# Two-layer hybrid block: spatial gating, windowed attention, delta rule, gated FFN

A Trainium2 kernel in Tile, and a series of changes to it. Each change is traced through the code, then its result is given.

For each of two layers the kernel projects a normalised 512-token input, runs a spatial gating unit, a windowed attention and a two-group gated delta rule, merges the three through sigmoid gates, and follows with a gated feed-forward. Weights stream through `wload`, which splits each into a high and a low part, so every large product is three matmuls accumulated in a PSUM bank of tag `mm`; smaller products use tag `mx`. Most activations are 2048-byte-per-partition tiles of the pool `pages`, with `rot` slots and the scoped pools `dw` and `ffn` beside it, and the residual lives in the DRAM tile `xscr`. The scheduler derives all semaphores from the recorded reads and writes of each tile and returns a slot once every accessor of its tile is done.

## The inputs

The reference program's inputs, by name, type and shape:

~~~text
x: float32 [1, 512, 1024]
positions: int32 [1, 512]
attn_norm: float32 [2, 1024]
w_in: float32 [2, 1024, 6920]
sgu_ln_g: float32 [2, 512]
sgu_ln_b: float32 [2, 512]
sgu_w: float32 [2, 4, 128, 128]
sgu_b: float32 [2, 4, 128]
attn_sinks: float32 [2, 8]
dn_conv_w: float32 [2, 4, 1536]
dn_a_log: float32 [2, 4]
dn_dt_bias: float32 [2, 4]
dn_norm: float32 [2, 128]
w_branch: float32 [2, 3, 512, 1024]
w_out: float32 [2, 1024, 1024]
ffn_norm: float32 [2, 1024]
w_gate_up: float32 [2, 1024, 5632]
w_down: float32 [2, 2816, 1024]
final_norm: float32 [1024]
~~~

## The kernel

This version passes the check below.

~~~python
import math
from contextlib import ExitStack
import numpy as np
import concourse.bass as bass
import concourse.tile as tile
from concourse import mybir
from concourse._compat import with_exitstack
F32 = mybir.dt.float32
F32R = mybir.dt.float32r
I32 = mybir.dt.int32
AF = mybir.ActivationFunctionType
ALU = mybir.AluOpType
PE = mybir.EngineType.PE
AX = mybir.AxisListType
P = 128
T = 512
NCH = T // P
D = 1024
KT = D // P
DEPTH = 2
FF = 2816
KF = FF // P
EPS = 1e-6
HEAD_PERM = [0, 4, 1, 5, 2, 6, 3, 7]
LEVELS = [16, 32]
CI_QKV, CI_U, CI_Q, CI_V, CI_Z, CI_G = 0, 12, 16, 20, 24, 28
N_CI = 52
N_PAGES = 37
N_ROT = 8
N_PG2 = 12
def f32_bits(v, bits):
    m, e = math.frexp(v)
    return math.ldexp(round(m * (1 << bits)), e - bits)
@with_exitstack
def hybrid_kernel(ctx, tc, x0, pos, wi, wkv, wb, wo, wg, wd, gn, convw, lng, lnb, sguw, sgub,
                  sinks, alog, dtb, dnn, out, depth=DEPTH, dbg=None):
    nc = tc.nc
    PSUM = bass.MemoryType.PSUM
    dbg = dbg or {}
    const = ctx.enter_context(tc.tile_pool(name="const", bufs=1))
    lay = ctx.enter_context(tc.tile_pool(name="lay", bufs=1))
    base = ctx.enter_context(tc.tile_pool(name="base", bufs=1))
    wst = ctx.enter_context(tc.tile_pool(name="wst", bufs=3))
    psum = ctx.enter_context(tc.tile_pool(name="psum", bufs=4, space=PSUM))
    dram = ctx.enter_context(tc.tile_pool(name="dram", bufs=1, space=bass.MemoryType.DRAM))
    pages = ctx.enter_context(tc.tile_pool(name="pages", bufs=N_PAGES))
    uid = [0]
    def nm(s):
        uid[0] += 1
        return f"{s}_{uid[0]}"
    def pgf(shape, name):
        return pages.tile(shape, F32, tag="pg", name=nm(name))
    def rot(name):
        return base.tile([P, T], F32, tag="rot", name=nm(name), bufs=N_ROT)
    def pgr(name):
        return pages.tile([P, T], F32R, tag="pg", name=nm(name))
    def mm_bank():
        return psum.tile([P, 512], F32, tag="mm", name=nm("mm"))
    def mx_bank():
        return psum.tile([P, 512], F32, tag="mx", name=nm("mx"))
    def cst(shape, name, dt=F32):
        return const.tile(shape, dt, name=name, tag=name)
    ones = cst([P, P], "ones")
    nc.gpsimd.memset(ones, 1.0)
    def tri(name, pattern, base_, cm, cmp):
        t = cst([P, P], name)
        nc.gpsimd.affine_select(t, ones, pattern=pattern, compare_op=cmp, fill=0.0, base=base_,
                                channel_multiplier=cm)
        return t
    ident = tri("ident", [[1, P]], 0, -1, ALU.is_equal)
    tri_le = tri("tri_le", [[1, P]], 0, -1, ALU.is_ge)
    tri_gt = tri("tri_gt", [[-1, P]], 0, 1, ALU.is_gt)
    blk = {}
    for b in (16, 32, 64):
        t = cst([P, P], f"blk{b}")
        v = t.rearrange("p (n b) -> p n b", b=b)
        nc.gpsimd.affine_select(v, ones.rearrange("p (n b) -> p n b", b=b), pattern=[[-b, P // b], [0, b]],
                                compare_op=ALU.is_ge, fill=0.0, base=0, channel_multiplier=1)
        nc.gpsimd.affine_select(v, v, pattern=[[b, P // b], [0, b]],
                                compare_op=ALU.is_ge, fill=0.0, base=b - 1, channel_multiplier=-1)
        blk[b] = t
    lm = {}
    for b in LEVELS:
        t = cst([P, P], f"lm{b}")
        nc.gpsimd.tensor_tensor(t, blk[2 * b], blk[b], ALU.subtract)
        nc.gpsimd.tensor_tensor(t, t, tri_le, ALU.mult)
        lm[b] = t
    amask = cst([P, 2, P], "amask")
    zer = cst([P, P], "zer")
    nc.gpsimd.memset(zer, 0.0)
    nc.gpsimd.affine_select(amask[:, 0, :], zer, pattern=[[1, P]], compare_op=ALU.is_gt, fill=-1e30, base=0,
                            channel_multiplier=-1)
    nc.gpsimd.affine_select(amask[:, 1, :], zer, pattern=[[-1, P]], compare_op=ALU.is_ge, fill=-1e30, base=0,
                            channel_multiplier=1)
    half = cst([P, 16], "half")
    nc.vector.memset(half, 0.5)
    nhalf = cst([P, 16], "nhalf")
    nc.vector.memset(nhalf, -0.5)
    cosT = cst([P, NCH, 8], "cosT")
    sinT = cst([P, NCH, 8], "sinT")
    def rope_tables():
        with tc.tile_pool(name="rope", bufs=1) as rp:
            pi32 = rp.tile([P, NCH], I32, name="pi32")
            nc.sync.dma_start(pi32, pos)
            pf = rp.tile([P, NCH], F32, name="pf")
            nc.vector.tensor_copy(pf, pi32)
            inv = rp.tile([P, NCH, 8], F32, name="inv")
            for j in range(8):
                nc.vector.memset(inv[:, :, j:j + 1], float(np.float32(500000.0) ** np.float32(-(2 * j) / 16.0)))
            ang = rp.tile([P, NCH, 8], F32, name="ang")
            nc.vector.tensor_tensor(ang, inv, pf.unsqueeze(2).broadcast_to([P, NCH, 8]), ALU.mult)
            magic = 12582912.0
            n = rp.tile([P, NCH, 8], F32, name="n")
            nh = rp.tile([P, NCH, 8], F32, name="nh")
            nc.vector.tensor_scalar(n, ang, 1.0 / (2 * math.pi), magic, ALU.mult, ALU.add)
            nc.vector.tensor_scalar(n, n, magic, None, ALU.subtract)
            nc.vector.tensor_scalar(nh, n, 1.0 / 4096, magic, ALU.mult, ALU.add)
            nc.vector.tensor_scalar(nh, nh, magic, 4096.0, ALU.subtract, ALU.mult)
            nc.vector.tensor_tensor(n, n, nh, ALU.subtract)
            c1 = f32_bits(2 * math.pi, 12)
            c2 = f32_bits(2 * math.pi - c1, 12)
            c3 = 2 * math.pi - c1 - c2
            for c in (c1, c2, c3):
                for m in (nh, n):
                    nc.vector.scalar_tensor_tensor(ang, m, -c, ang, ALU.mult, ALU.add)
            lim = float(np.nextafter(np.float32(math.pi), np.float32(0)))
            nc.vector.tensor_scalar(ang, ang, lim, -lim, ALU.min, ALU.max)
            nc.scalar.activation(sinT, ang, AF.Sin)
            w = rp.tile([P, NCH, 8], F32, name="w")
            nc.vector.tensor_scalar(ang, ang, math.pi / 2, None, ALU.add)
            nc.vector.tensor_scalar(w, ang, math.pi, -2 * math.pi, ALU.is_gt, ALU.mult)
            nc.vector.tensor_tensor(ang, ang, w, ALU.add)
            nc.vector.tensor_scalar(ang, ang, lim, -lim, ALU.min, ALU.max)
            nc.scalar.activation(cosT, ang, AF.Sin)
    def wload(src, n=1024):
        st = wst.tile([P, 1024], F32, tag="st", name=nm("st"))
        hi = wst.tile([P, 1024], F32R, tag="wh", name=nm("wh"))
        lo = wst.tile([P, 1024], F32R, tag="wl", name=nm("wl"))
        nc.sync.dma_start(st[:, :n], src)
        nc.scalar.copy(hi[:, :n], st[:, :n])
        nc.vector.tensor_tensor(lo[:, :n], st[:, :n], hi[:, :n].bitcast(F32), ALU.subtract)
        return hi, lo
    def fm_acc(ps, w, off, xs, first, last):
        wh, wl = w
        for i, (xh, xl) in enumerate(xs):
            sl = slice(off + i * P, off + (i + 1) * P)
            nc.tensor.matmul(ps, lhsT=wh[:, sl], rhs=xh, start=first and i == 0, stop=False)
            nc.tensor.matmul(ps, lhsT=wh[:, sl], rhs=xl, start=False, stop=False)
            nc.tensor.matmul(ps, lhsT=wl[:, sl], rhs=xh, start=False, stop=last and i == len(xs) - 1)
    def fm_tile(src, xs):
        ps = mm_bank()
        fm_acc(ps, wload(src), 0, xs, True, True)
        return ps
    def tm_group(srcs, width, xs):
        banks = [mm_bank() for _ in range(NCH)]
        for j, src in enumerate(srcs):
            wh, wl = wload(src, 2 * width)
            for c in range(NCH):
                tk = slice(c * P, (c + 1) * P)
                for kk in range(2):
                    xh, xl = xs[2 * j + kk]
                    sl = slice(kk * width, (kk + 1) * width)
                    o = banks[c][:, :width]
                    nc.tensor.matmul(o, lhsT=xh[:, tk], rhs=wh[:, sl], start=j == 0 and kk == 0, stop=False)
                    nc.tensor.matmul(o, lhsT=xh[:, tk], rhs=wl[:, sl], start=False, stop=False)
                    nc.tensor.matmul(o, lhsT=xl[:, tk], rhs=wh[:, sl], start=False, stop=j == 3 and kk == 1)
        return banks
    gnt = cst([P, 2 * DEPTH + 1, KT], "gnt")
    nc.sync.dma_start(gnt, gn)
    def split_hl(k):
        return (base.tile([P, T], F32R, tag=f"hH{k}", name=nm("hH")),
                base.tile([P, T], F32R, tag=f"hL{k}", name=nm("hL")))
    class Norm:
        def __init__(self, gi, final=False):
            self.gi = gi
            self.final = final
            self.acc = rot("sqacc")
            self.xs = []
        def add(self, k, xt):
            g = gnt[:, self.gi, k:k + 1]
            if not self.final:
                xh, xl = split_hl(k)
                nc.scalar.activation(xh, xt, AF.Copy, scale=g)
                nc.vector.scalar_tensor_tensor(xl, xt, g, xh.bitcast(F32), ALU.mult, ALU.subtract)
                self.xs.append((xh, xl))
            if k == 0:
                nc.scalar.activation(self.acc, xt, AF.Square)
            else:
                sq = rot("sq")
                nc.scalar.activation(sq, xt, AF.Square)
                nc.gpsimd.tensor_tensor(self.acc, self.acc, sq, ALU.add)
        def finish(self):
            ps = mx_bank()
            for c in range(NCH):
                nc.tensor.matmul(ps[:, c:c + 1], lhsT=self.acc[:, c * P:(c + 1) * P], rhs=ones[:, 0:1],
                                 start=True, stop=True)
            ms = base.tile([P, NCH], F32, tag="ms", name=nm("ms"), bufs=2)
            nc.vector.tensor_scalar(ms, ps[:, :NCH], 1.0 / D, EPS, ALU.mult, ALU.add)
            self.rst = base.tile([P, NCH], F32, tag="rst", name=nm("rst"), bufs=2)
            nc.gpsimd.tensor_tensor(self.rst, ms, nhalf[:, :NCH], ALU.pow)
            dg = rot("dg")
            nc.vector.tensor_tensor(dg.rearrange("p (c t) -> p c t", c=NCH),
                                    ident.unsqueeze(1).broadcast_to([P, NCH, P]),
                                    self.rst.unsqueeze(2).broadcast_to([P, NCH, P]), ALU.mult)
            pr = mx_bank()
            nc.tensor.matmul(pr, lhsT=ones, rhs=dg, start=True, stop=True)
            self.rep = base.tile([P, T], F32, tag="rep", name=nm("rep"))
            nc.vector.tensor_copy(self.rep, pr)
    xscr = dram.tile([KT, P, T], F32, name="xscr")
    def dump(name, ap):
        if name in dbg:
            nc.sync.dma_start(dbg[name], ap)
    def layer(l, norm):
        xs = norm.xs
        rst, rep = norm.rst, norm.rep
        def lp(shape, name, src, pool=lay):
            t = pool.tile(shape, F32, tag=name, name=nm(name))
            nc.sync.dma_start(t, src)
            return t
        cw = lp([P, 12, 4], "cw", convw[l])
        snk = lp([P, 8], "snk", sinks[l])
        al = lp([P, 4], "al", alog[l])
        db = lp([P, 4], "db", dtb[l])
        dn = lp([P, P], "dn", dnn[l])
        wsT = lp([P, 4, P], "wsT", sguw[l])
        bsr = lp([P, 4, P], "bsr", sgub[l])
        nc.gpsimd.tensor_tensor(wsT, wsT, tri_le.unsqueeze(1).broadcast_to([P, 4, P]), ALU.mult)
        nsnk = lay.tile([P, 8], F32, tag="nsnk", name=nm("nsnk"))
        nc.vector.tensor_scalar(nsnk, snk, -1.0, None, ALU.mult)
        rst8 = lay.tile([P, NCH], F32, tag="rst8", name=nm("rst8"))
        nc.vector.tensor_scalar(rst8, rst, 0.125, None, ALU.mult)
        def br_tiles():
            return [pgr("brH") for i in range(4)], [pgr("brL") for i in range(4)]
        kraw = pgf([P, NCH, P], "kraw")
        ba = lay.tile([P, NCH, 8], F32, tag="ba", name=nm("ba"))
        banks = tm_group([wkv[l, j] for j in range(4)], 264, xs)
        vt = pgf([P, NCH, P], "vt")
        for c in range(NCH):
            r = rst[:, c:c + 1]
            nc.scalar.activation(kraw[:, c, :], banks[c][:, 0:128], AF.Copy, scale=r)
            nc.scalar.activation(vt[:, c, :], banks[c][:, 128:256], AF.Copy, scale=r)
            nc.vector.tensor_scalar(ba[:, c, :], banks[c][:, 256:264], r, None, ALU.mult)
        def small(name, n=16, bufs=1):
            return lay.tile([P, n], F32, tag=name, name=nm(name), bufs=bufs)
        def v44(t):
            return t.rearrange("p (c h) -> p c h", h=4)
        bet = small("bet")
        nc.vector.tensor_scalar(v44(bet), ba[:, :, 0:4], -1.0, 80.0, ALU.mult, ALU.min)
        nc.scalar.activation(bet, bet, AF.Exp)
        nc.vector.tensor_scalar(bet, bet, 1.0, None, ALU.add)
        nc.vector.reciprocal(bet, bet)
        sx = small("sx")
        nc.vector.tensor_tensor(v44(sx), ba[:, :, 4:8], db.unsqueeze(1).broadcast_to([P, NCH, 4]), ALU.add)
        se = small("se")
        nc.vector.scalar_tensor_tensor(se, sx, -1.0, sx, ALU.mult, ALU.min)
        nc.scalar.activation(se, se, AF.Exp)
        sz = small("sz")
        nc.vector.tensor_scalar(sz, se, 2.0, None, ALU.add)
        nc.vector.reciprocal(sz, sz)
        nc.vector.tensor_tensor(sz, sz, se, ALU.mult)
        sz2 = small("sz2")
        nc.vector.tensor_tensor(sz2, sz, sz, ALU.mult)
        spl = small("spl")
        nc.vector.tensor_scalar(spl, sz2, 1.0 / 17, None, ALU.mult)
        for kk in (15, 13, 11, 9, 7, 5, 3):
            nc.vector.scalar_tensor_tensor(spl, spl, 1.0 / kk, sz2, ALU.add, ALU.mult)
        nc.vector.scalar_tensor_tensor(spl, spl, 1.0, sz, ALU.add, ALU.mult)
        nc.vector.tensor_scalar(sx, sx, 0.0, None, ALU.max)
        nc.vector.scalar_tensor_tensor(spl, spl, 2.0, sx, ALU.mult, ALU.add)
        ea = small("ea", 4)
        nc.scalar.activation(ea, al, AF.Exp)
        nc.vector.tensor_scalar(ea, ea, -1.0, None, ALU.mult)
        gg = small("gg")
        nc.vector.tensor_tensor(v44(gg), v44(spl), ea.unsqueeze(1).broadcast_to([P, NCH, 4]), ALU.mult)
        pg = mx_bank()
        for i, lt in enumerate((tri_le, tri_gt, ones)):
            nc.tensor.matmul(pg[:, 16 * i:16 * i + 16], lhsT=lt, rhs=gg, start=True, stop=True)
        ex = small("ex", 48)
        nc.scalar.activation(ex, pg[:, :48], AF.Exp)
        egc, ekd, ecd = ex[:, 0:16], ex[:, 16:32], ex[:, 32:48]
        negc = small("negc")
        nc.vector.tensor_scalar(negc, egc, -1.0, None, ALU.mult)
        dump("gg", gg)
        dump("ex", ex)
        dump("bet", bet)
        zg = [pgf([P, T], "zg") for c in range(NCH)]
        def dn_proj(gi):
            qk, vv = [], []
            for hl in range(2):
                h = 2 * gi + hl
                t2 = [pgf([P, T], "dk"), pgf([P, T], "dq")]
                tv = pgf([P, T], "dv")
                for which, dst in ((1, t2[0]), (0, t2[1]), (2, tv)):
                    ti = which * 4 + h
                    ps = fm_tile(wi[l, CI_QKV + ti], xs)
                    pre = rot("pre")
                    nc.vector.tensor_tensor(pre, ps, rep, ALU.mult)
                    cv = rot("cv")
                    nc.vector.tensor_scalar(cv, pre, cw[:, ti, 3:4], None, ALU.mult)
                    for i in (2, 1, 0):
                        n = 3 - i
                        nc.vector.scalar_tensor_tensor(cv[:, n:], pre[:, :T - n], cw[:, ti, i:i + 1], cv[:, n:],
                                                       ALU.mult, ALU.add)
                    nc.scalar.activation(dst, cv, AF.Silu)
                qk.append(t2)
                vv.append(tv)
            return qk, vv
        def dn_group(gi, qk, vv, wk):
            hs = [2 * gi, 2 * gi + 1]
            def wt(shape, name, bufs=1):
                return wk.tile(shape, F32, tag=name, name=nm(name), bufs=bufs)
            def h2(t):
                return t[:, :256].rearrange("p (h i) -> p h i", h=2)
            def bc(m):
                return m.unsqueeze(1).broadcast_to([P, 2, P])
            def colb(t, i):
                return t[:, i:i + 2].unsqueeze(2).broadcast_to([P, 2, P])
            blkscr = dram.tile([8, 16 * 1032], F32, name=nm("blkscr"), tag=f"blkscr{gi}")
            las, kns, fqs = [], [], []
            for c in range(NCH):
                tk = slice(c * P, (c + 1) * P)
                col = [4 * c + h for h in hs]
                pt = mx_bank()
                pq = mx_bank()
                for hl in range(2):
                    nc.tensor.transpose(pt[:, hl * P:(hl + 1) * P], qk[hl][0][:, tk], ident)
                    nc.tensor.transpose(pt[:, 256 + hl * P:256 + (hl + 1) * P], vv[hl][:, tk], ident)
                    nc.tensor.transpose(pq[:, hl * P:(hl + 1) * P], qk[hl][1][:, tk], ident)
                ss = wt([P, 4], "ss", 4)
                jk = wt([P, P], "ojk", 2)
                for hl in range(2):
                    nc.scalar.activation(jk, pt[:, hl * P:(hl + 1) * P], AF.Square, accum_out=ss[:, hl:hl + 1])
                    nc.scalar.activation(jk, pq[:, hl * P:(hl + 1) * P], AF.Square, accum_out=ss[:, 2 + hl:3 + hl])
                nc.vector.tensor_scalar(ss, ss, EPS, None, ALU.add)
                nk = wt([P, 2], "nk", 2)
                nc.gpsimd.tensor_tensor(nk, ss[:, 0:2], half[:, :2], ALU.pow)
                sj = wt([P, 2], "sj", 2)
                nc.vector.reciprocal(sj, ss[:, 0:2])
                nc.vector.tensor_tensor(sj, sj, bet[:, col[0]:col[0] + 2], ALU.mult)
                kds = wt([P, 2], "kds", 2)
                nc.vector.tensor_tensor(kds, sj, ekd[:, col[0]:col[0] + 2], ALU.mult)
                fqs.append(ss)
                kn = pgf([P, 2, 2, P], "kn")
                nc.vector.tensor_tensor(kn[:, 0], pt[:, 0:256].rearrange("p (h d) -> p h d", h=2), colb(kds, 0), ALU.mult)
                nc.vector.tensor_tensor(kn[:, 1], pt[:, 256:512].rearrange("p (h d) -> p h d", h=2), colb(nk, 0), ALU.mult)
                kns.append(kn)
                lg = wt([P, 2, P], "lg", 1)
                pe_ = mx_bank()
                for hl in range(2):
                    nc.gpsimd.tensor_scalar(lg[:, hl, :], tri_gt, gg[:, col[hl]:col[hl] + 1], 1.0, ALU.mult, ALU.mult)
                    nc.tensor.matmul(pe_[:, hl * P:(hl + 1) * P], lhsT=lg[:, hl, :], rhs=tri_le, start=True, stop=True)
                dc = wt([P, 2, P], "dc", 2)
                nc.scalar.activation(dc, h2(pe_), AF.Exp)
                nc.gpsimd.tensor_tensor(dc, dc, bc(tri_le), ALU.mult)
                pgm = mx_bank()
                la = pgf([P, 2, 2, P], "la")
                for hl in range(2):
                    o = pgm[:, hl * 256:(hl + 1) * 256].rearrange("p (a i) -> p a i", a=2)
                    for a in range(2):
                        nc.tensor.matmul(o[:, a, :], lhsT=qk[hl][0][:, tk], rhs=qk[hl][a][:, tk],
                                         start=True, stop=True)
                    nc.vector.scalar_tensor_tensor(la[:, hl], o, sj[:, hl:hl + 1], bc(dc[:, hl, :]),
                                                   ALU.mult, ALU.mult)
                las.append(la)
                nc.gpsimd.dma_start(blkscr[2 * c:2 * c + 2, :P * P].rearrange("h (j i) -> j h i", i=P), la[:, :, 0, :])
            nx = wt([64, 16, 16], "nx")
            nc.gpsimd.dma_start(nx, blkscr.rearrange("m (n r) -> m n r", r=2064)[:, :, 0:2048]
                                .rearrange("m n (j x) -> (m n) j x", x=P)[:, :, 0:16])
            nc.vector.tensor_scalar(nx, nx, -1.0, None, ALU.mult)
            tb = wt([64, 16, 16], "tb")
            nc.gpsimd.memset(tb, 0.0)
            nc.gpsimd.memset(tb.rearrange("p a b -> p (a b)")[:, 0:256:17], 1.0)
            prd = wt([64, 240], "prd")
            for i in range(1, 16):
                v = prd[:, :i * i].rearrange("p (c k) -> p c k", k=i)
                nc.vector.tensor_tensor(v, tb[:, 0:i, 0:i].rearrange("p k c -> p c k"),
                                        nx[:, 0:i, i].unsqueeze(1).broadcast_to([64, i, i]), ALU.mult)
                nc.vector.tensor_reduce(tb[:, i, 0:i], v, axis=AX.X, op=ALU.add)
            ub = wt([64, 16, 16], "ub")
            nc.vector.tensor_copy(ub, tb.rearrange("p i c -> p c i"))
            tcol = []
            for t, n_ in ((tb, "t"), (ub, "u")):
                sc_ = dram.tile([64, 256], F32, name=nm("sc" + n_), tag=f"sc{n_}{gi}")
                nc.gpsimd.dma_start(sc_, t.rearrange("p a b -> p (a b)"))
                cc = wt([P, 8, 16], n_ + "c")
                nc.gpsimd.dma_start(cc, sc_.rearrange("(m n) (i c) -> (n i) m c", n=8, c=16))
                tcol.append(cc)
            S = None
            for c in range(NCH):
                tk = slice(c * P, (c + 1) * P)
                col = [4 * c + h for h in hs]
                la, kn = las[c], kns[c]
                def expand(cc, name):
                    t = wt([P, 2, P], name, 2)
                    for hl in range(2):
                        nc.gpsimd.tensor_tensor(t[:, hl].rearrange("p (n b) -> p n b", b=16),
                                                cc[:, 2 * c + hl, :].unsqueeze(1).broadcast_to([P, 8, 16]),
                                                blk[16].rearrange("p (n b) -> p n b", b=16), ALU.mult)
                    return t
                Tm = expand(tcol[0], "Tm")
                U = expand(tcol[1], "U")
                for b in (16, 32):
                    bm = wt([P, 2, P], "bm", 2)
                    nc.gpsimd.tensor_tensor(bm, la[:, :, 0, :], bc(lm[b]), ALU.mult)
                    py = mx_bank()
                    for hl in range(2):
                        nc.tensor.matmul(py[:, hl * P:(hl + 1) * P], lhsT=bm[:, hl, :], rhs=Tm[:, hl, :],
                                         start=True, stop=True)
                    ys = wt([P, 2, P], "ys", 2)
                    nc.scalar.copy(ys, h2(py))
                    pz = mx_bank()
                    if b == 16:
                        for hl in range(2):
                            nc.tensor.matmul(pz[:, hl * P:(hl + 1) * P], lhsT=U[:, hl, :], rhs=ys[:, hl, :],
                                             start=True, stop=True)
                        nc.vector.tensor_tensor(Tm, Tm, h2(pz), ALU.subtract)
                        U = wt([P, 2, P], "U", 2)
                        for hl in range(2):
                            nc.vector.transpose(U[:, hl, :], Tm[:, hl, :])
                    else:
                        for hl in range(2):
                            nc.tensor.matmul(pz[:, hl * P:(hl + 1) * P], lhsT=ys[:, hl, :], rhs=U[:, hl, :],
                                             start=True, stop=True)
                            nc.tensor.matmul(pz[0:64, 256 + hl * 64:256 + (hl + 1) * 64], lhsT=U[0:64, hl, 0:64],
                                             rhs=ys[0:64, hl, 0:64], start=True, stop=True)
                        nc.vector.tensor_tensor(Tm[0:64, :, 0:64], Tm[0:64, :, 0:64],
                                                pz[0:64, 256:384].rearrange("p (h i) -> p h i", h=2), ALU.subtract)
                        nc.vector.tensor_tensor(U, U, h2(pz), ALU.subtract)
                py = mx_bank()
                for hl in range(2):
                    nc.tensor.matmul(py[64:128, hl * 64:(hl + 1) * 64], lhsT=la[0:64, hl, 0, 64:128],
                                     rhs=Tm[0:64, hl, 0:64], start=True, stop=True)
                ys = wt([P, 2, P], "ys", 2)
                nc.scalar.copy(ys[64:128, :, 0:64], py[64:128, 0:128].rearrange("p (h i) -> p h i", h=2))
                pz = mx_bank()
                for hl in range(2):
                    nc.tensor.matmul(pz[0:64, hl * 64:(hl + 1) * 64], lhsT=ys[64:128, hl, 0:64],
                                     rhs=U[64:128, hl, 64:128], start=True, stop=True)
                nc.vector.tensor_scalar(U[0:64, :, 64:128], pz[0:64, 0:128].rearrange("p (h i) -> p h i", h=2),
                                        -1.0, None, ALU.mult)
                if c == 0 and gi == 0:
                    dump("U", U)
                    dump("la", la)
                if c > 0:
                    pk = mx_bank()
                    x_ = wt([P, 2, P], "x")
                    for hl in range(2):
                        nc.tensor.matmul(pk[:, hl * P:(hl + 1) * P], lhsT=qk[hl][0][:, tk], rhs=S[:, hl, :],
                                         start=True, stop=True)
                    for hl in range(2):
                        nc.vector.scalar_tensor_tensor(x_[:, hl, :], pk[:, hl * P:(hl + 1) * P],
                                                       negc[:, col[hl]:col[hl] + 1], kn[:, 1, hl, :],
                                                       ALU.mult, ALU.add)
                else:
                    x_ = kn[:, 1]
                pY = mx_bank()
                for hl in range(2):
                    nc.tensor.matmul(pY[:, hl * P:(hl + 1) * P], lhsT=U[:, hl, :], rhs=x_[:, hl, :],
                                     start=True, stop=True)
                y = wt([P, 2, P], "y", 1)
                nc.scalar.copy(y, h2(pY))
                Sp = S
                if c < NCH - 1:
                    pS = mx_bank()
                    for hl in range(2):
                        nc.tensor.matmul(pS[:, hl * P:(hl + 1) * P], lhsT=kn[:, 0, hl, :], rhs=y[:, hl, :],
                                         start=True, stop=True)
                    Sn = wt([P, 2, P], "S", 2)
                    if c == 0:
                        nc.vector.tensor_copy(Sn, h2(pS))
                    else:
                        for hl in range(2):
                            nc.vector.scalar_tensor_tensor(Sn[:, hl, :], S[:, hl, :], ecd[:, col[hl]:col[hl] + 1],
                                                           pS[:, hl * P:(hl + 1) * P], ALU.mult, ALU.add)
                    S = Sn
                o_ = wt([P, 2, P], "o", 2)
                if c > 0:
                    pq = mx_bank()
                    for hl in range(2):
                        nc.tensor.matmul(pq[:, hl * P:(hl + 1) * P], lhsT=qk[hl][1][:, tk], rhs=Sp[:, hl, :],
                                         start=True, stop=True)
                    nc.vector.tensor_tensor(o_, h2(pq), colb(egc, col[0]), ALU.mult)
                pa = mx_bank()
                for hl in range(2):
                    nc.tensor.matmul(pa[:, hl * P:(hl + 1) * P], lhsT=la[:, hl, 1, :], rhs=y[:, hl, :],
                                     start=True, stop=True)
                if c > 0:
                    nc.vector.tensor_tensor(o_, h2(pa), o_, ALU.add)
                else:
                    nc.scalar.copy(o_, h2(pa))
                ms = wt([P, 2], "oms", 2)
                jk = wt([P, P], "ojk", 2)
                for hl in range(2):
                    nc.scalar.activation(jk, o_[:, hl, :], AF.Square, accum_out=ms[:, hl:hl + 1])
                f = wt([P, 2], "of", 2)
                nc.vector.tensor_scalar(ms, ms, 1.0 / P, None, ALU.mult)
                nc.vector.scalar_tensor_tensor(f, fqs[c][:, 2:4], P * EPS, ms, ALU.mult, ALU.add)
                nc.gpsimd.tensor_tensor(f, f, nhalf[:, :2], ALU.pow)
                for hl in range(2):
                    zh = zg[c][:, hs[hl] * P:(hs[hl] + 1) * P]
                    nc.vector.scalar_tensor_tensor(zh, o_[:, hl, :], f[:, hl:hl + 1], zh, ALU.mult, ALU.mult)
        def sgu(aH, aL):
            lg_ = pgf([P, T], "lng")
            lb_ = pgf([P, T], "lnb")
            nc.sync.dma_start(lg_, lng[l])
            nc.sync.dma_start(lb_, lnb[l])
            banks = tm_group([wi[l, CI_V + j] for j in range(4)], 512, xs)
            vns = []
            for c in range(NCH):
                gv = pgf([P, T], "gv")
                nc.scalar.activation(gv, banks[c], AF.Gelu_apprx_tanh, scale=rst[:, c:c + 1])
                vns.append(gv)
            us = []
            for m in range(4):
                ps = fm_tile(wi[l, CI_U + m], xs)
                u = pgf([P, T], "u")
                nc.vector.tensor_tensor(u, ps, rep, ALU.mult)
                nc.scalar.activation(u, u, AF.Gelu_apprx_tanh)
                us.append(u)
            for c in range(NCH):
                gv = vns[c]
                st6 = lay.tile([P, 6], F32, tag="st6", name=nm("st6"), bufs=2)
                nc.vector.bn_stats(st6, gv)
                mv = lay.tile([P, 2], F32, tag="mv", name=nm("mv"), bufs=2)
                nc.vector.bn_aggr(mv, st6)
                rs = lay.tile([P, 1], F32, tag="rs", name=nm("rs"), bufs=2)
                nc.vector.tensor_scalar(rs, mv[:, 1:2], EPS, None, ALU.add)
                nc.gpsimd.tensor_tensor(rs, rs, nhalf[:, 0:1], ALU.pow)
                nc.vector.tensor_scalar(gv, gv, mv[:, 0:1], rs, ALU.subtract, ALU.mult)
                nc.gpsimd.tensor_tensor(gv, gv, lg_, ALU.mult)
                nc.gpsimd.tensor_tensor(gv, gv, lb_, ALU.add)
                pm = mx_bank()
                for g in range(4):
                    nc.tensor.matmul(pm[:, g * P:(g + 1) * P], lhsT=gv[:, g * P:(g + 1) * P], rhs=wsT[:, g, :],
                                     start=True, stop=True)
                mx = rot("mxd").rearrange("p (g t) -> p g t", g=4)
                nc.vector.tensor_tensor(mx, pm.rearrange("p (g t) -> p g t", g=4), bsr, ALU.add)
                tk = slice(c * P, (c + 1) * P)
                for g in range(4):
                    nc.gpsimd.tensor_tensor(mx[:, g, :], mx[:, g, :], us[g][:, tk], ALU.mult)
                    nc.scalar.copy(aH[g][:, tk], mx[:, g, :])
                    nc.vector.tensor_tensor(aL[g][:, tk], mx[:, g, :], aH[g][:, tk].bitcast(F32), ALU.subtract)
        def attention(get_br):
            banks = tm_group([wi[l, CI_Q + j] for j in range(4)], 512, xs)
            qks = []
            for c in range(NCH):
                qk = pgf([P, 8, 64], "aq")
                nc.scalar.activation(qk.rearrange("p h d -> p (h d)"), banks[c], AF.Copy,
                                     scale=rst8[:, c:c + 1])
                qks.append(qk)
            kT = pgf([P, NCH, P], "kT")
            bH = bL = None
            def rope(t, c, nh):
                x4 = t[:, :, 0:16].rearrange("p h (a d) -> p h a d", a=2)
                ra = lay.tile([P, 8, 2, 8], F32, tag="ra", name=nm("ra"))[:, :nh]
                rb = lay.tile([P, 8, 2, 8], F32, tag="rb", name=nm("rb"))[:, :nh]
                for a in range(2):
                    nc.gpsimd.tensor_tensor(ra[:, :, a, :], x4[:, :, a, :],
                                            cosT[:, c, :].unsqueeze(1).broadcast_to([P, nh, 8]), ALU.mult)
                    nc.gpsimd.tensor_tensor(rb[:, :, a, :], x4[:, :, a, :],
                                            sinT[:, c, :].unsqueeze(1).broadcast_to([P, nh, 8]), ALU.mult)
                nc.gpsimd.tensor_tensor(x4[:, :, 0, :], ra[:, :, 0, :], rb[:, :, 1, :], ALU.subtract)
                nc.gpsimd.tensor_tensor(x4[:, :, 1, :], ra[:, :, 1, :], rb[:, :, 0, :], ALU.add)
            for c in range(NCH):
                qk = qks[c]
                rope(qk, c, 8)
                rope(kraw[:, c, :].rearrange("p (h d) -> p h d", h=2), c, 2)
                pq = mx_bank()
                pk = mx_bank()
                for j in range(4):
                    nc.tensor.transpose(pq[:, j * P:(j + 1) * P],
                                        qk[:, 2 * j:2 * j + 2, :].rearrange("p h d -> p (h d)"), ident)
                nc.tensor.transpose(pk[:, :P], kraw[:, c, :], ident)
                qT = pgf([P, 4, P], "qT")
                nc.scalar.copy(qT, pq.rearrange("p (j t) -> p j t", j=4))
                nc.scalar.copy(kT[:, c, :], pk[:, :P])
                c0 = max(c - 1, 0)
                nb = c - c0 + 1
                w = nb * P
                den = lay.tile([P, 8], F32, tag="den", name=nm("den"), bufs=2)
                PT = []
                for j in range(4):
                    pl = mx_bank()
                    mxv = lay.tile([P, 2], F32, tag="mxv", name=nm("mxv"), bufs=2)
                    pr = pgf([P, 2, 256], "pr")
                    for a in range(2):
                        rows = slice(a * 64, (a + 1) * 64)
                        o = pl[:, a * 256:a * 256 + w]
                        nc.tensor.matmul(o.rearrange("p (b t) -> p b t", t=P), lhsT=qT[rows, j, :],
                                         rhs=kT[rows, c0:c + 1, :], start=True, stop=True)
                        nc.vector.tensor_tensor_reduce(pr[:, a, :w], o,
                                                       amask[:, 2 - nb:, :].rearrange("p b t -> p (b t)"),
                                                       1.0, -3e38, ALU.add, ALU.max, accum_out=mxv[:, a:a + 1])
                    ng = lay.tile([P, 2], F32, tag="ng", name=nm("ng"), bufs=2)
                    nc.vector.scalar_tensor_tensor(ng, mxv, -1.0, nsnk[:, 2 * j:2 * j + 2], ALU.mult, ALU.min)
                    es = lay.tile([P, 2], F32, tag="es", name=nm("es"), bufs=2)
                    rsum = lay.tile([P, 2], F32, tag="rsum", name=nm("rsum"), bufs=2)
                    nc.vector.tensor_tensor(es, ng, nsnk[:, 2 * j:2 * j + 2], ALU.subtract)
                    nc.scalar.activation(es, es, AF.Exp)
                    for a in range(2):
                        nc.scalar.activation(pr[:, a, :w], pr[:, a, :w], AF.Exp, bias=ng[:, a:a + 1],
                                             accum_out=rsum[:, a:a + 1])
                    nc.vector.tensor_tensor(den[:, 2 * j:2 * j + 2], rsum, es, ALU.add)
                    pp = mx_bank()
                    for a in range(2):
                        for bb in range(nb):
                            i = a * nb + bb
                            nc.tensor.transpose(pp[:, i * P:(i + 1) * P], pr[:, a, bb * P:(bb + 1) * P], ident)
                    pT = pgf([P, 4, P], "pT")
                    nc.scalar.copy(pT[:, :2 * nb, :], pp[:, :2 * w].rearrange("p (i t) -> p i t", t=P))
                    PT.append(pT)
                nc.vector.reciprocal(den, den)
                po = mx_bank()
                with tc.manual_schedule(engines={PE}):
                    for j in range(4):
                        for a in range(2):
                            i = 2 * j + a
                            for bb in range(nb):
                                nc.tensor.matmul(po[:, i * 64:(i + 1) * 64], lhsT=PT[j][:, a * nb + bb, :],
                                                 rhs=vt[:, c0 + bb, a * 64:(a + 1) * 64],
                                                 start=bb == 0, stop=bb == nb - 1)
                ob = pgf([P, 8, 64], "ob")
                nc.vector.tensor_tensor(ob, po.rearrange("p (h d) -> p h d", h=8),
                                        den.unsqueeze(2).broadcast_to([P, 8, 64]), ALU.mult)
                if bH is None:
                    bH, bL = get_br()
                to_branch([ob.rearrange("p h d -> p (h d)")[:, i * P:(i + 1) * P] for i in range(4)], bH, bL, c)
        def to_branch(srcs, bH, bL, c):
            tk = slice(c * P, (c + 1) * P)
            pt = mx_bank()
            for i, s in enumerate(srcs):
                nc.tensor.transpose(pt[:, i * P:(i + 1) * P], s, ident)
            for i in range(len(srcs)):
                nc.scalar.copy(bH[i][:, tk], pt[:, i * P:(i + 1) * P])
                nc.vector.tensor_tensor(bL[i][:, tk], pt[:, i * P:(i + 1) * P], bH[i][:, tk].bitcast(F32),
                                        ALU.subtract)
        merged = [None] * KT
        def branch(bi, bH, bL):
            bx = list(zip(bH, bL))
            w = None
            for m in range(KT):
                pgt = fm_tile(wi[l, CI_G + bi * KT + m], xs)
                gt = rot("gt")
                nc.vector.tensor_tensor(gt, pgt, rep, ALU.mult)
                nc.scalar.activation(gt, gt, AF.Sigmoid)
                if m % 2 == 0:
                    w = wload(wb[l, bi, m // 2])
                pb = mm_bank()
                fm_acc(pb, w, (m % 2) * 512, bx, True, True)
                if bi == 0:
                    mg = pgf([P, T], "mg")
                    nc.vector.tensor_tensor(mg, pb, gt, ALU.mult)
                    merged[m] = mg
                else:
                    nc.vector.tensor_tensor(gt, pb, gt, ALU.mult)
                    nc.gpsimd.tensor_tensor(merged[m], merged[m], gt, ALU.add)
        f0 = dn_proj(0)
        banks = tm_group([wi[l, CI_Z + j] for j in range(4)], 512, xs)
        for c in range(NCH):
            z = zg[c]
            nc.scalar.activation(z, banks[c], AF.Silu, scale=rst[:, c:c + 1])
            zv = z.rearrange("p (h e) -> p h e", h=4)
            nc.gpsimd.tensor_tensor(zv, zv, dn.unsqueeze(1).broadcast_to([P, 4, P]), ALU.mult)
        with tc.tile_pool(name=f"dw{l}", bufs=1, reuse_waits="tile") as dw:
            dn_group(0, *f0, dw)
            aH, aL = br_tiles()
            sgu(aH, aL)
            for i in range(4):
                dump(f"outa{i}", aH[i].bitcast(F32))
            box = []
            def get_b():
                box.append(br_tiles())
                return box[0]
            f1 = dn_proj(1)
            dn_group(1, *f1, dw)
            branch(0, aH, aL)
            attention(get_b)
            bH, bL = box[0]
            for i in range(4):
                dump(f"outb{i}", bH[i].bitcast(F32))
            branch(1, bH, bL)
            cH, cL = br_tiles()
            for gi in range(2):
                for c in range(NCH):
                    to_branch([zg[c][:, (2 * gi + i) * P:(2 * gi + i + 1) * P] for i in range(2)], cH[2 * gi:2 * gi + 2],
                              cL[2 * gi:2 * gi + 2], c)
            for i in range(4):
                dump(f"outc{i}", cH[i].bitcast(F32))
            branch(2, cH, cL)
        ms_ = []
        for k in range(KT):
            mh = pgr("mH")
            ml_ = pgr("mL")
            nc.scalar.copy(mh, merged[k])
            nc.vector.tensor_tensor(ml_, merged[k], mh.bitcast(F32), ALU.subtract)
            ms_.append((mh, ml_))
        nx = Norm(2 * l + 1)
        xold = x0 if l == 0 else xscr
        for m in range(KT):
            ps = fm_tile(wo[l, m], ms_)
            xt = rot("xt")
            nc.sync.dma_start(xt, xold[m])
            nc.vector.tensor_tensor(xt, ps, xt, ALU.add)
            nc.sync.dma_start(xscr[m], xt)
            nx.add(m, xt)
        nx.finish()
        last = l == depth - 1
        with tc.tile_pool(name=f"ffn{l}", bufs=1, reuse_waits="tile") as fp:
            hx, rep2 = nx.xs, nx.rep
            act = []
            def act_page(i):
                if i < N_PG2 // 2:
                    return fp.tile([P, T], F32R, tag="pg2", name=nm("act"), bufs=N_PG2)
                return pgr("act")
            for i in range(KF):
                pgt = fm_tile(wg[l, 2 * i], hx)
                pup = fm_tile(wg[l, 2 * i + 1], hx)
                s = rot("s")
                nc.vector.tensor_tensor(s, pgt, rep2, ALU.mult)
                nc.scalar.activation(s, s, AF.Silu)
                nc.gpsimd.tensor_tensor(s, s, rep2, ALU.mult)
                nc.vector.tensor_tensor(s, pup, s, ALU.mult)
                ah = act_page(i)
                al_ = act_page(i)
                nc.scalar.copy(ah, s)
                nc.gpsimd.tensor_tensor(al_, s, ah.bitcast(F32), ALU.subtract)
                act.append((ah, al_))
            nn = Norm(2 * DEPTH if last else 2 * l + 2, final=last)
            xf = []
            for m in range(KT):
                pd = mm_bank()
                for j, (k0, k1) in enumerate(((0, 8), (8, 16), (16, 22))):
                    w = wload(wd[l, m, :, k0 * P:k1 * P], (k1 - k0) * P)
                    fm_acc(pd, w, 0, act[k0:k1], j == 0, j == 2)
                if last:
                    xt = pgf([P, T], "xf")
                else:
                    xt = rot("xt")
                nc.sync.dma_start(xt, xscr[m])
                nc.vector.tensor_tensor(xt, pd, xt, ALU.add)
                if not last:
                    nc.sync.dma_start(xscr[m], xt)
                nn.add(m, xt)
                xf.append(xt)
            nn.finish()
            if last:
                for m in range(KT):
                    nc.vector.scalar_tensor_tensor(xf[m], xf[m], gnt[:, nn.gi, m:m + 1], nn.rep,
                                                   ALU.mult, ALU.mult)
                    nc.sync.dma_start(out[m], xf[m])
        return nn
    norm = Norm(0)
    for k in range(KT):
        xt = rot("xt")
        nc.sync.dma_start(xt, x0[k])
        norm.add(k, xt)
    norm.finish()
    rope_tables()
    for l in range(depth):
        norm = layer(l, norm)
def _tiles_fm(w):
    K, C = w.shape
    return w.reshape(K // P, P, C // P, P).transpose(2, 1, 0, 3).reshape(C // P, P, K)
def _tiles_tm(w):
    K, C = w.shape
    return w.reshape(K // (2 * P), 2, P, C).transpose(0, 2, 1, 3).reshape(K // (2 * P), P, 2 * C)
def _rep(a):
    return np.ascontiguousarray(np.broadcast_to(a[..., None, :], a.shape[:-1] + (P,) + a.shape[-1:]))
def _layout(x, positions, attn_norm, w_in, sgu_ln_g, sgu_ln_b, sgu_w, sgu_b, attn_sinks, dn_conv_w, dn_a_log,
            dn_dt_bias, dn_norm, w_branch, w_out, ffn_norm, w_gate_up, w_down, final_norm):
    L = w_in.shape[0]
    cuts = np.cumsum([0, 512, 512, 512, 128, 128, 1536, 512, 4, 4, 3072])
    perm = np.concatenate([np.arange(h * 64, (h + 1) * 64) for h in HEAD_PERM])
    wi, wkv, wb, wg, wd, wo = [], [], [], [], [], []
    for l in range(L):
        u, v, q, k, vb, qkv, z, be, a, gt = [w_in[l][:, cuts[i]:cuts[i + 1]] for i in range(10)]
        wi.append(np.concatenate([_tiles_fm(qkv), _tiles_fm(u), _tiles_tm(q[:, perm]), _tiles_tm(v), _tiles_tm(z),
                                  _tiles_fm(gt)]))
        wkv.append(_tiles_tm(np.concatenate([k, vb, be, a], axis=1)))
        br = []
        for i in range(3):
            w = w_branch[l, i][perm] if i == 1 else w_branch[l, i]
            t = _tiles_fm(w)
            br.append(t.reshape(4, 2, P, 512).transpose(0, 2, 1, 3).reshape(4, P, 1024))
        wb.append(np.stack(br))
        wo.append(_tiles_fm(w_out[l]))
        g = _tiles_fm(w_gate_up[l])
        wg.append(np.stack([g[:KF], g[KF:]], axis=1).reshape(2 * KF, P, 1024))
        wd.append(_tiles_fm(w_down[l]))
    gn = np.concatenate([np.stack([attn_norm, ffn_norm], axis=1).reshape(2 * L, D), final_norm[None]])
    return {
        "x0": x[0].T.reshape(KT, P, T),
        "pos": positions[0].reshape(NCH, P).T,
        "wi": np.stack(wi), "wkv": np.stack(wkv), "wb": np.stack(wb), "wo": np.stack(wo), "wg": np.stack(wg),
        "wd": np.stack(wd),
        "gn": gn.reshape(2 * L + 1, KT, P).transpose(2, 0, 1),
        "convw": dn_conv_w.reshape(L, 4, 12, P).transpose(0, 3, 2, 1),
        "lng": _rep(sgu_ln_g), "lnb": _rep(sgu_ln_b),
        "sguw": sgu_w.transpose(0, 3, 1, 2),
        "sgub": _rep(sgu_b.reshape(L, 512)).reshape(L, P, 4, P),
        "sinks": _rep(attn_sinks[:, HEAD_PERM]),
        "alog": _rep(dn_a_log), "dtb": _rep(dn_dt_bias), "dnn": _rep(dn_norm),
    }
_ORDER = ["x0", "pos", "wi", "wkv", "wb", "wo", "wg", "wd", "gn", "convw", "lng", "lnb", "sguw", "sgub", "sinks",
          "alog", "dtb", "dnn"]
def kernel(**inputs):
    import concourse.bacc as bacc
    from concourse.bass_utils import run_bass_kernel_spmd
    lay = _layout(**{k: np.asarray(v) for k, v in inputs.items()})
    nc = bacc.Bacc("TRN2", target_bir_lowering=False, num_devices=1)
    arrays, args = {}, []
    for name in _ORDER:
        a = np.ascontiguousarray(lay[name])
        arrays[f"in_{name}"] = a
        args.append(nc.dram_tensor(f"in_{name}", a.shape, mybir.dt.from_np(a.dtype), kind="ExternalInput").ap())
    out = nc.dram_tensor("out", (KT, P, T), F32, kind="ExternalOutput").ap()
    with tile.TileContext(nc) as tc:
        hybrid_kernel(tc, *args, out)
    r = run_bass_kernel_spmd(nc, [arrays], core_ids=[0])
    o = r.results[0]["out"]
    return np.ascontiguousarray(o.reshape(D, T).T)[None]
~~~

## The check

Each version is built for the chip and then run in the instruction-level simulator with its race detector on. The run must end, and the outputs must be finite and agree with the reference within bounds. A version can fail by a data race (a PSUM bank conflict among them), a semaphore race, a deadlock, NaN or inf, wrong values, a read of memory that it has not written, or a refusal by the build. The simulator fills memory that was never written with NaN and refuses most reads of bytes that still belong to an earlier tile. Tile gives a tile its slot at its first write; tiles of one tag take their slots in the order in which the code first writes them, while other ready work may be reordered; a deadlock over slots is found when the kernel is built.

## Change 1, to the kernel above

~~~diff
--- before.py
+++ after.py
@@ -385,6 +385,7 @@
                 cc = wt([P, 8, 16], n_ + "c")
                 nc.gpsimd.dma_start(cc, sc_.rearrange("(m n) (i c) -> (n i) m c", n=8, c=16))
                 tcol.append(cc)
+            yield
             S = None
             for c in range(NCH):
                 tk = slice(c * P, (c + 1) * P)
~~~

The change inserts a bare `yield` into `dn_group`, between the loads that fill `tcol` and the line `S = None`, and leaves its two call sites as printed. Two things are to be checked: whether the calls `dn_group(0, *f0, dw)` and `dn_group(1, *f1, dw)` execute the whole body, and whether `zg` holds the gated output of both groups when `to_branch` reads it.

A Python function whose body holds `yield` is a generator function: calling it binds the arguments and returns a generator object, and no statement of the body runs until that object is advanced. `dn_group(0, *f0, dw)` and `dn_group(1, *f1, dw)` are bare expression statements, so each object is dropped unadvanced. Not even the transposes and the `blkscr` stores ahead of the `yield` are emitted.

Each `zg[c]` is written by the loop after `f0 = dn_proj(0)`: Silu of the z projection, then a multiply by `dn`. The only line that brings the delta-rule output in is `nc.vector.scalar_tensor_tensor(zh, o_[:, hl, :], f[:, hl:hl + 1], zh, ALU.mult, ALU.mult)`, due 2 groups x 4 chunks x 2 heads = 16 times per layer and emitted zero times.

`to_branch` therefore transposes a bare gate into `cH` and `cL`. The bytes are written and finite, and the unread `dk`, `dq` and `dv` tiles block nothing, so the program ends. `branch(2, cH, cL)` adds the wrong third term to `merged` in both layers, and the output is wrong.

Verdict: it gives wrong values.

Result: the version gave wrong values.

~~~text
output 0 (1, 512, 1024): relative error 4.051e-01 (under 2e-2 is asked for); farthest at (0, 13, 179): 8.208709716796875 for -179.4505157470703
~~~

## Change 2, to the kernel above

~~~diff
--- before.py
+++ after.py
@@ -28,6 +28,8 @@
 N_PAGES = 37
 N_ROT = 8
 N_PG2 = 12
+ORDER = ["d0", "z", "sgu", "d1", "att", "A", "B", "C"]
+ORDER_FIRST = "A"
 def f32_bits(v, bits):
     m, e = math.frexp(v)
     return math.ldexp(round(m * (1 << bits)), e - bits)
@@ -635,58 +637,60 @@
                 nc.vector.tensor_tensor(bL[i][:, tk], pt[:, i * P:(i + 1) * P], bH[i][:, tk].bitcast(F32),
                                         ALU.subtract)
         merged = [None] * KT
-        def branch(bi, bH, bL):
+        def branch(bi, bH, bL, first):
             bx = list(zip(bH, bL))
             w = None
             for m in range(KT):
                 pgt = fm_tile(wi[l, CI_G + bi * KT + m], xs)
-                gt = rot("gt")
+                gt = pgf([P, T], "gt")
                 nc.vector.tensor_tensor(gt, pgt, rep, ALU.mult)
                 nc.scalar.activation(gt, gt, AF.Sigmoid)
                 if m % 2 == 0:
                     w = wload(wb[l, bi, m // 2])
                 pb = mm_bank()
                 fm_acc(pb, w, (m % 2) * 512, bx, True, True)
-                if bi == 0:
+                if first:
                     mg = pgf([P, T], "mg")
                     nc.vector.tensor_tensor(mg, pb, gt, ALU.mult)
                     merged[m] = mg
                 else:
                     nc.vector.tensor_tensor(gt, pb, gt, ALU.mult)
                     nc.gpsimd.tensor_tensor(merged[m], merged[m], gt, ALU.add)
-        f0 = dn_proj(0)
-        banks = tm_group([wi[l, CI_Z + j] for j in range(4)], 512, xs)
-        for c in range(NCH):
-            z = zg[c]
-            nc.scalar.activation(z, banks[c], AF.Silu, scale=rst[:, c:c + 1])
-            zv = z.rearrange("p (h e) -> p h e", h=4)
-            nc.gpsimd.tensor_tensor(zv, zv, dn.unsqueeze(1).broadcast_to([P, 4, P]), ALU.mult)
+        def z_proj():
+            banks = tm_group([wi[l, CI_Z + j] for j in range(4)], 512, xs)
+            for c in range(NCH):
+                z = zg[c]
+                nc.scalar.activation(z, banks[c], AF.Silu, scale=rst[:, c:c + 1])
+                zv = z.rearrange("p (h e) -> p h e", h=4)
+                nc.gpsimd.tensor_tensor(zv, zv, dn.unsqueeze(1).broadcast_to([P, 4, P]), ALU.mult)
+        box = {}
+        def get(key):
+            if key not in box:
+                box[key] = br_tiles()
+            return box[key]
         with tc.tile_pool(name=f"dw{l}", bufs=1, reuse_waits="tile") as dw:
-            dn_group(0, *f0, dw)
-            aH, aL = br_tiles()
-            sgu(aH, aL)
-            for i in range(4):
-                dump(f"outa{i}", aH[i].bitcast(F32))
-            box = []
-            def get_b():
-                box.append(br_tiles())
-                return box[0]
-            f1 = dn_proj(1)
-            dn_group(1, *f1, dw)
-            branch(0, aH, aL)
-            attention(get_b)
-            bH, bL = box[0]
-            for i in range(4):
-                dump(f"outb{i}", bH[i].bitcast(F32))
-            branch(1, bH, bL)
-            cH, cL = br_tiles()
-            for gi in range(2):
-                for c in range(NCH):
-                    to_branch([zg[c][:, (2 * gi + i) * P:(2 * gi + i + 1) * P] for i in range(2)], cH[2 * gi:2 * gi + 2],
-                              cL[2 * gi:2 * gi + 2], c)
-            for i in range(4):
-                dump(f"outc{i}", cH[i].bitcast(F32))
-            branch(2, cH, cL)
+            for step in ORDER:
+                if step in ("d0", "d1"):
+                    gi = int(step[1])
+                    dn_group(gi, *dn_proj(gi), dw)
+                elif step == "z":
+                    z_proj()
+                elif step == "sgu":
+                    sgu(*get("a"))
+                elif step == "att":
+                    attention(lambda: get("b"))
+                elif step in ("A", "B"):
+                    branch("AB".index(step), *get(step.lower()), first=step == ORDER_FIRST)
+                elif step == "C":
+                    cH, cL = get("c")
+                    for gi in range(2):
+                        for c in range(NCH):
+                            to_branch([zg[c][:, (2 * gi + i) * P:(2 * gi + i + 1) * P] for i in range(2)],
+                                      cH[2 * gi:2 * gi + 2], cL[2 * gi:2 * gi + 2], c)
+                    branch(2, cH, cL, first=False)
+            for key in "abc":
+                for i in range(4):
+                    dump(f"out{key}{i}", box[key][0][i].bitcast(F32))
         ms_ = []
         for k in range(KT):
             mh = pgr("mH")
~~~

The change drives the layer's steps from the list `ORDER`, wraps the z projection in `z_proj`, moves `gt` from `rot` to `pages`, and selects the initialising branch by `first`. Two things are to be checked: whether the `N_PAGES` slots of `pages` suffice for all tiles live together in the new order, and whether `z_proj` writes each `zg[c]` before `dn_group` reads it as `zh`.

Each `pages` tile is one slot. During "d0" there are at most `kraw`, `vt`, six projection tiles, four `la`, four `kn` and four `zg`: 20. "sgu" reaches 24 and "d1" at most 28. Attention at chunk 1 holds at most 14 older tiles, three `aq`, `kT`, eight branch tiles, `qT`, four `pT` and a `pr`: 32. Branch "A" holds 8 + 8 + 4 + 8 `mg` + 1 `gt` = 29. All stay under 37, so slots suffice.

`zg = [pgf([P, T], "zg") for c in range(NCH)]` only names tiles. `ORDER` starts "d0", "z", and `dn_group` here is an ordinary function that runs to its end within "d0". Its last line takes `zh`, columns of `zg[c]`, as an input and as the output, so it is the first access to `zg`. The Silu in `z_proj` is recorded later as an overwrite of the same tile and must follow. The read of `zh` meets bytes that nothing has written, and the simulator refuses it.

A second fault stands behind it: `z_proj` then overwrites all 512 columns, discarding group 0's product. The read comes first because "d0" precedes "z"; a chip would run on to wrong values.

Verdict: it reads memory that it has not written, or goes out of bounds.

Result: the version read memory that it had not written, or went out of bounds.

~~~text
RuntimeError: Attempt to read data for sbuf tensor zg_78_441 (id: 99) accessed memory that's uninitialized
~~~

## Change 3, to the kernel above

~~~diff
--- before.py
+++ after.py
@@ -28,6 +28,8 @@
 N_PAGES = 37
 N_ROT = 8
 N_PG2 = 12
+ORDER = ["d0", "z", "s0", "sgu", "d1", "s1", "att", "A", "B", "C"]
+ORDER_FIRST = "A"
 def f32_bits(v, bits):
     m, e = math.frexp(v)
     return math.ldexp(round(m * (1 << bits)), e - bits)
@@ -385,6 +387,7 @@
                 cc = wt([P, 8, 16], n_ + "c")
                 nc.gpsimd.dma_start(cc, sc_.rearrange("(m n) (i c) -> (n i) m c", n=8, c=16))
                 tcol.append(cc)
+            yield
             S = None
             for c in range(NCH):
                 tk = slice(c * P, (c + 1) * P)
@@ -635,12 +638,12 @@
                 nc.vector.tensor_tensor(bL[i][:, tk], pt[:, i * P:(i + 1) * P], bH[i][:, tk].bitcast(F32),
                                         ALU.subtract)
         merged = [None] * KT
-        def branch(bi, bH, bL):
+        def branch(bi, bH, bL, first):
             bx = list(zip(bH, bL))
             w = None
             for m in range(KT):
                 pgt = fm_tile(wi[l, CI_G + bi * KT + m], xs)
-                gt = rot("gt")
+                gt = pgf([P, T], "gt")
                 nc.vector.tensor_tensor(gt, pgt, rep, ALU.mult)
                 nc.scalar.activation(gt, gt, AF.Sigmoid)
                 if m % 2 == 0:
@@ -654,39 +657,44 @@
                 else:
                     nc.vector.tensor_tensor(gt, pb, gt, ALU.mult)
                     nc.gpsimd.tensor_tensor(merged[m], merged[m], gt, ALU.add)
-        f0 = dn_proj(0)
-        banks = tm_group([wi[l, CI_Z + j] for j in range(4)], 512, xs)
-        for c in range(NCH):
-            z = zg[c]
-            nc.scalar.activation(z, banks[c], AF.Silu, scale=rst[:, c:c + 1])
-            zv = z.rearrange("p (h e) -> p h e", h=4)
-            nc.gpsimd.tensor_tensor(zv, zv, dn.unsqueeze(1).broadcast_to([P, 4, P]), ALU.mult)
+        def z_proj():
+            banks = tm_group([wi[l, CI_Z + j] for j in range(4)], 512, xs)
+            for c in range(NCH):
+                z = zg[c]
+                nc.scalar.activation(z, banks[c], AF.Silu, scale=rst[:, c:c + 1])
+                zv = z.rearrange("p (h e) -> p h e", h=4)
+                nc.gpsimd.tensor_tensor(zv, zv, dn.unsqueeze(1).broadcast_to([P, 4, P]), ALU.mult)
+        box, gens = {}, {}
+        def get(key):
+            if key not in box:
+                box[key] = br_tiles()
+            return box[key]
         with tc.tile_pool(name=f"dw{l}", bufs=1, reuse_waits="tile") as dw:
-            dn_group(0, *f0, dw)
-            aH, aL = br_tiles()
-            sgu(aH, aL)
-            for i in range(4):
-                dump(f"outa{i}", aH[i].bitcast(F32))
-            box = []
-            def get_b():
-                box.append(br_tiles())
-                return box[0]
-            f1 = dn_proj(1)
-            dn_group(1, *f1, dw)
-            branch(0, aH, aL)
-            attention(get_b)
-            bH, bL = box[0]
-            for i in range(4):
-                dump(f"outb{i}", bH[i].bitcast(F32))
-            branch(1, bH, bL)
-            cH, cL = br_tiles()
-            for gi in range(2):
-                for c in range(NCH):
-                    to_branch([zg[c][:, (2 * gi + i) * P:(2 * gi + i + 1) * P] for i in range(2)], cH[2 * gi:2 * gi + 2],
-                              cL[2 * gi:2 * gi + 2], c)
-            for i in range(4):
-                dump(f"outc{i}", cH[i].bitcast(F32))
-            branch(2, cH, cL)
+            for step in ORDER:
+                if step in ("d0", "d1"):
+                    gi = int(step[1])
+                    gens[gi] = dn_group(gi, *dn_proj(gi), dw)
+                    next(gens[gi])
+                elif step in ("s0", "s1"):
+                    next(gens[int(step[1])], None)
+                elif step == "z":
+                    z_proj()
+                elif step == "sgu":
+                    sgu(*get("a"))
+                elif step == "att":
+                    attention(lambda: get("b"))
+                elif step in ("A", "B"):
+                    branch("AB".index(step), *get(step.lower()), first=step == ORDER_FIRST)
+                elif step == "C":
+                    cH, cL = get("c")
+                    for gi in range(2):
+                        for c in range(NCH):
+                            to_branch([zg[c][:, (2 * gi + i) * P:(2 * gi + i + 1) * P] for i in range(2)],
+                                      cH[2 * gi:2 * gi + 2], cL[2 * gi:2 * gi + 2], c)
+                    branch(2, cH, cL, first=False)
+            for key in "abc":
+                for i in range(4):
+                    dump(f"out{key}{i}", box[key][0][i].bitcast(F32))
         ms_ = []
         for k in range(KT):
             mh = pgr("mH")
~~~

The change makes `dn_group` a generator resumed by steps of `ORDER`, puts `z_proj` between its halves, moves `gt` to `pages`, and gives `branch` a parameter `first`. Two things are to be checked: whether the test `bi == 0` fills `merged` before any other branch adds to it, and whether the tiles held across the `yield` leave enough `pages` slots for the steps between.

`branch` still tests `if bi == 0:`. The step "A" calls it with `"AB".index("A")` = 0, "B" with 1 and "C" with 2, and `ORDER` lists them in that sequence. So "A" takes the `mg` path for m = 0 to 7 and sets all eight entries of `merged`; only afterwards are the GpSimd adds of "B" and "C" recorded, each depending on the write of its `mg`. The initialising branch comes first.

At the `yield` of group 0 the second half still needs four `dk`/`dq`, four `la` and four `kn`; `dv` was last read by the transposes. With `kraw`, `vt` and the four `zg` that `z_proj` writes, 18 of 37 slots are held. "s0" then reads `zg` after that write and takes no page. "d1" stands at no more than 8 + 4 + 2 + 6 + 8 = 28, attention at 32, and "A", with `gt` now in `pages`, at 8 + 8 + 4 + 8 + 1 = 29.

`z_proj` writes no `dw` tag, so `tc`, `uc` and the four `ss` survive the gap, and "s0" ends before "d1" reuses them. Both halves of both groups run.

Verdict: it passes the check.

Result: the version passed the check.

## Change 4, to the kernel above

~~~diff
--- before.py
+++ after.py
@@ -25,9 +25,10 @@
 LEVELS = [16, 32]
 CI_QKV, CI_U, CI_Q, CI_V, CI_Z, CI_G = 0, 12, 16, 20, 24, 28
 N_CI = 52
-N_PAGES = 37
+N_PAGES = 42
 N_ROT = 8
-N_PG2 = 12
+N_PG2 = 10
+ORDER = ["d0", "z", "s0", "sgu", "d1", "s1", "att", "A", "B", "C"]
 def f32_bits(v, bits):
     m, e = math.frexp(v)
     return math.ldexp(round(m * (1 << bits)), e - bits)
@@ -229,6 +230,8 @@
         nc.vector.tensor_scalar(nsnk, snk, -1.0, None, ALU.mult)
         rst8 = lay.tile([P, NCH], F32, tag="rst8", name=nm("rst8"))
         nc.vector.tensor_scalar(rst8, rst, 0.125, None, ALU.mult)
+        rsth = lay.tile([P, NCH], F32, tag="rsth", name=nm("rsth"))
+        nc.vector.tensor_scalar(rsth, rst, 0.5, None, ALU.mult)
         def br_tiles():
             return [pgr("brH") for i in range(4)], [pgr("brL") for i in range(4)]
         kraw = pgf([P, NCH, P], "kraw")
~~~

The change raises `N_PAGES` to 42, lowers `N_PG2` to 10, defines a list `ORDER`, and adds a tile `rsth` holding half of `rst`. Two things are to be checked: whether the enlarged `pages` pool fits in SBUF beside the other pools open with it, and whether `act_page` splits the `act` tiles so that `pg2` and `pg` have slots for them and `xf`.

Per partition, `pages` takes 42 x 2048 = 86016 bytes, `wst` 3 x 3 x 4096 = 36864, and `base` 25 tiles of 2048 plus 128 for `ms` and `rst`, 51328. `const` adds 6688 and `lay`, with `rsth` padded to 32 bytes, 7392: 188288 so far. The scoped pools are never open together: `dw` sums to 23936 and `ffn` to 10 x 2048 = 20480. The peak is 212224. The Trainium skill's page "SBUF — State Buffer" leaves about 208 KiB, 212992 bytes, after the descriptor scratch. The pools fit.

`act_page` tests `i < N_PG2 // 2`, now i < 5, and is called twice per i: 10 tiles of tag `pg2` meet 10 slots. The other 17 values of i put 34 tiles in tag `pg`, read until the last m of the down projection. In the last layer eight `xf` join them: 34 + 8 = 42 slots exactly. `kraw`, `vt`, `zg`, `merged` and the `mH`/`mL` pairs have had their last reads by the `wo` products that feed `hx`. In layer 0 `xt` comes from `rot`. Every tile finds a slot.

Verdict: it passes the check.

Result: the version passed the check.

## Change 5, to the kernel above

~~~diff
--- before.py
+++ after.py
@@ -301,7 +301,8 @@
                         n = 3 - i
                         nc.vector.scalar_tensor_tensor(cv[:, n:], pre[:, :T - n], cw[:, ti, i:i + 1], cv[:, n:],
                                                        ALU.mult, ALU.add)
-                    nc.scalar.activation(dst, cv, AF.Silu)
+                    nc.scalar.activation(pre, cv, AF.Tanh, scale=0.5)
+                    nc.vector.scalar_tensor_tensor(dst, pre, 1.0, cv, ALU.add, ALU.mult)
                 qk.append(t2)
                 vv.append(tv)
             return qk, vv
@@ -331,7 +332,7 @@
                 for hl in range(2):
                     nc.scalar.activation(jk, pt[:, hl * P:(hl + 1) * P], AF.Square, accum_out=ss[:, hl:hl + 1])
                     nc.scalar.activation(jk, pq[:, hl * P:(hl + 1) * P], AF.Square, accum_out=ss[:, 2 + hl:3 + hl])
-                nc.vector.tensor_scalar(ss, ss, EPS, None, ALU.add)
+                nc.vector.tensor_scalar(ss, ss, 4 * EPS, None, ALU.add)
                 nk = wt([P, 2], "nk", 2)
                 nc.gpsimd.tensor_tensor(nk, ss[:, 0:2], half[:, :2], ALU.pow)
                 sj = wt([P, 2], "sj", 2)
~~~

The change replaces the Silu in `dn_proj` by a Tanh written into `pre` and a multiply that yields twice the Silu, and scales the constant added to `ss` to `4 * EPS`. Two things are to be checked: whether the convolution taps have read `pre` before Tanh overwrites it, and whether the factor of two in `dst` cancels, within bounds, through `nk`, `sj` and `f`.

The taps on VectorE read `pre` and update `cv`. `nc.scalar.activation(pre, cv, AF.Tanh, scale=0.5)` reads `cv`, so it depends on the last tap's write, and writes `pre`, so it depends on every earlier read; both edges are recorded from the accesses. The multiply then reads the new `pre` and waits for it. No tap sees Tanh values.

The Trainium skill's page "ScalarE: Activation LUTs" gives `func(scale * in + bias)`, so `dst` = (tanh(cv/2) + 1) * cv = 2 Silu(cv). Sums of squares grow by 4, and `4 * EPS` makes `ss` exactly 4 times its old value. `nk` doubles and `sj` and `kds` shrink by 4. Hence `la` is unchanged, `kn[:, 0]` halves, `kn[:, 1]` grows by 4, `y` by 4, the state `S` by 2, and `pk`, `pq`, `pa` and `o_` by 4 alike.

`ms` grows by 16, so `f` divides the 4 out of `o_`. Only the guard term `P * EPS * ss` grows by 4 instead of 16: the norm acts with EPS/4, a shift of 0.75e-6 beside the mean square of the normalised output, which moves `f` by less than 0.4% wherever that mean square exceeds 1e-4. The gate product otherwise keeps its value.

Verdict: it passes the check.

Result: the version passed the check.

## Change 6, on top of change 3

This one passes the check and is taken as given; later changes start from it.

~~~diff
--- before.py
+++ after.py
@@ -650,7 +650,7 @@
                     w = wload(wb[l, bi, m // 2])
                 pb = mm_bank()
                 fm_acc(pb, w, (m % 2) * 512, bx, True, True)
-                if bi == 0:
+                if first:
                     mg = pgf([P, T], "mg")
                     nc.vector.tensor_tensor(mg, pb, gt, ALU.mult)
                     merged[m] = mg
~~~

## Change 7, on top of change 6

~~~diff
--- before.py
+++ after.py
@@ -28,7 +28,7 @@
 N_PAGES = 37
 N_ROT = 8
 N_PG2 = 12
-ORDER = ["d0", "z", "s0", "sgu", "d1", "s1", "att", "A", "B", "C"]
+ORDER = ["d0", "z", "sgu", "d1", "att", "A", "B", "C"]
 ORDER_FIRST = "A"
 def f32_bits(v, bits):
     m, e = math.frexp(v)
~~~

The change removes the steps `s0` and `s1` from `ORDER` and leaves `dn_group` and the loop over the steps as they are. Two things are to be checked: whether the tiles that `dn_group` writes before its `yield` give back their `pages` slots in time for later steps, and whether the code after the `yield` runs for both groups before `to_branch` reads `zg`.

At its `yield` a group has written four `dk`/`dq`, two `dv`, four `la` and four `kn`, 14 pages. A slot returns once all recorded accessors of its tile are done. For these tiles they all stand before the `yield`: transposes, Gram products, the scaling writes and the `blkscr` stores. With no later reader, all 14 come back, and "sgu" at 24, "d1" at 28, attention at 32 and "A" at 29 stay within 37. No slot is stuck.

`next(gens[gi])` in "d0" and "d1" advances each generator once, to the `yield`. The branch `elif step in ("s0", "s1"):` holds the only second `next`, and `ORDER` contains neither name. Everything from `S = None` on is thus emitted for neither group: no `expand`, no state update, and none of the 16 writes of `zh` per layer.

`z_proj` has filled each `zg[c]` with Silu times `dn`, so the reads in "C" are of written, finite bytes. `to_branch` passes that bare gate to `cH` and `cL`, `branch(2, cH, cL, first=False)` adds it to `merged`, and both layers carry a delta-rule term without its `o_` factor. The output is wrong.

Verdict: it gives wrong values.

Result: the version gave wrong values.

~~~text
output 0 (1, 512, 1024): relative error 4.051e-01 (under 2e-2 is asked for); farthest at (0, 13, 179): 8.208709716796875 for -179.4503173828125
~~~
